# A change to a kernel

A Trainium2 kernel in Tile. Each change is traced through the code before it is run; then its result is given, and at the end why.

## The inputs

From the reference program:

~~~python
D_MODEL = 1024
BATCH = 1
SEQ = 2048
DEPTH = 1
D_MIX = D_MODEL
HEAD_DIM = 64
D_HYENA = D_MIX // 2
D_FOURIER = D_MIX - D_HYENA
N_HYENA_HEADS = D_HYENA // HEAD_DIM
N_FOURIER_GROUPS = D_FOURIER // HEAD_DIM
N_MIX_HEADS = N_HYENA_HEADS + N_FOURIER_GROUPS
D_IN_PROJ = 3 * D_HYENA + D_FOURIER
SHORT_CONV = 3
FILTER_EMB = 33
FILTER_BANDS = (FILTER_EMB - 1) // 2
FILTER_ORDER = 64
N_INNER_MLPS = 2
DECAY_FAST_PCT = 0.3
DECAY_SLOW_PCT = 1.5
DECAY_TARGET = 1e-2
N_GROUPS = 4
EXPERTS_PER_GROUP = 8
N_EXPERTS = N_GROUPS * EXPERTS_PER_GROUP
TOP_K = 2
D_EXPERT = D_MODEL // 2
MOE_BLOCK = 128
EPS = 1e-6
kernel_name = "hyena_fnet_hier_moe_block"
_drawn_inputs = setup_inputs
def setup_inputs(seed: int = 0) -> dict:
    key = jax.random.key(seed)
    ks = jax.random.split(key, 24)
    f32 = jnp.float32
    n = lambda k, shape, s: (jax.random.normal(k, shape, f32) * s)
    return {
        'x': n(ks[0], (BATCH, SEQ, D_MODEL), 1.0),
        'norm1_g': 1.0 + n(ks[1], (DEPTH, D_MODEL), 0.02),
        'w_in': n(ks[2], (DEPTH, D_MODEL, D_IN_PROJ), D_MODEL ** -0.5),
        'conv_w': n(ks[3], (DEPTH, SHORT_CONV, 3 * D_HYENA), SHORT_CONV ** -0.5),
        'conv_b': n(ks[4], (DEPTH, 3 * D_HYENA), 0.02),
        'f_w_in': n(ks[5], (DEPTH, FILTER_EMB, FILTER_ORDER), FILTER_EMB ** -0.5),
        'f_b_in': n(ks[6], (DEPTH, FILTER_ORDER), 0.1),
        'f_w_mid': n(ks[7], (DEPTH, N_INNER_MLPS, FILTER_ORDER, FILTER_ORDER), FILTER_ORDER ** -0.5),
        'f_b_mid': n(ks[8], (DEPTH, N_INNER_MLPS, FILTER_ORDER), 0.1),
        'f_freq': 1.0 + n(ks[9], (DEPTH, N_INNER_MLPS + 1, FILTER_ORDER), 0.1),
        'f_w_out': n(ks[10], (DEPTH, FILTER_ORDER, 2 * D_HYENA), FILTER_ORDER ** -0.5),
        'f_bias': n(ks[11], (DEPTH, D_HYENA), 1.0),
        'mix_g': 1.0 + n(ks[12], (DEPTH, D_MIX), 0.02),
        'w_out': n(ks[13], (DEPTH, D_MIX, D_MODEL), D_MIX ** -0.5),
        'norm2_g': 1.0 + n(ks[14], (DEPTH, D_MODEL), 0.02),
        'w_group': n(ks[15], (DEPTH, D_MODEL, N_GROUPS), D_MODEL ** -0.5),
        'b_group': n(ks[16], (DEPTH, N_GROUPS), 0.01),
        'w_router': n(ks[17], (DEPTH, N_GROUPS, D_MODEL, EXPERTS_PER_GROUP), D_MODEL ** -0.5),
        'b_router': n(ks[18], (DEPTH, N_GROUPS, EXPERTS_PER_GROUP), 0.01),
        'w_gate': n(ks[19], (DEPTH, N_EXPERTS, D_MODEL, D_EXPERT), D_MODEL ** -0.5),
        'w_up': n(ks[20], (DEPTH, N_EXPERTS, D_MODEL, D_EXPERT), D_MODEL ** -0.5),
        'w_down': n(ks[21], (DEPTH, N_EXPERTS, D_EXPERT, D_MODEL), D_EXPERT ** -0.5),
        'final_g': 1.0 + n(ks[22], (D_MODEL,), 0.02),
    }
def setup_inputs(seed=0):
    import zlib
    import numpy as np
    out = dict(_drawn_inputs(seed))
    spreads = {}
    factors = {'f_b_in': 4.553,
     'f_b_mid': 4.09,
     'f_freq': 4.988,
     'b_group': 8.0,
     'b_router': 4.119,
     'final_g': 2.823}
    for name, (base, spread) in spreads.items():
        noise = np.random.default_rng([zlib.crc32(name.encode()), seed]).standard_normal(out[name].shape)
        drawn = base * np.exp(spread * noise) if base else spread * noise
        out[name] = jnp.asarray(drawn.astype(out[name].dtype))
    for name, factor in factors.items():
        out[name] = (out[name] * factor).astype(out[name].dtype)
    return out
~~~

## The kernel

This version passes the check below. Parts that the changes do not touch are left out, as marked.

~~~python
import math
from contextlib import ExitStack
import numpy as np
import concourse.bass as bass
import concourse.tile as tile
from concourse import mybir
from concourse.masks import make_identity
F32 = mybir.dt.float32
F32R = mybir.dt.float32r
BF = mybir.dt.bfloat16
I32 = mybir.dt.int32
AF = mybir.ActivationFunctionType
ALU = mybir.AluOpType
AX = mybir.AxisListType
PSUM = bass.MemoryType.PSUM
DRAM = bass.MemoryType.DRAM
P = 128
L = 2048
D = 1024
DH = 512
NT = L // P
EPS = 1e-6
NE = 32
CAP = 160
DE = 512
DX = D + 16
MAXB = 64
NRAW = 16
NHL = 9
LOAD_AHEAD = 20
OVG = 4
OVD = 2
SKEW = (2, 3, 4)
GROUPS = {3: 4, 7: 4, 11: 4, 15: 4}
CUT_AHEAD = 6
MAGIC = 12582912.0
TWO_PI_A = 6.28125
TWO_PI_B = float(np.float32(2 * math.pi - 6.28125))
def _r11(x):
    u = np.ascontiguousarray(x, np.float32).view(np.uint32)
    return ((u + np.uint32(0x7FF) + ((u >> np.uint32(12)) & np.uint32(1))) & np.uint32(0xFFFFF000)).view(np.float32)
def _split(c):
    hi = _r11(c)
    return hi, _r11(c - hi.astype(np.float64))
def fft_tables(T):
    N = 2 * L
    r = np.arange(32)
    def first(n):
        ph = 2 * np.pi * ((n[..., None] * r) % N) / N
        w = np.stack([np.cos(ph), -np.sin(ph)], axis=-1)
        w[..., 0, 0] = 1.0
        w[..., 0, 1] = 1.0 - 2.0 * ((n // 64) % 2)
        return w.reshape(*n.shape, 64)
    g, m, a = np.arange(16), np.arange(4), np.arange(32)
    w = first(64 * a[None, :, None] + 16 * m[None, None, :] + g[:, None, None])
# ... lines 56 to 91 left out
def tables():
# ... lines 93 to 98 left out
    T = {"c_z": np.ascontiguousarray(z.T.astype(f))}
# ... lines 100 to 132 left out
    T["c_row"] = np.concatenate([np.arange(4, 0, -1), np.arange(8, 0, -1), 4096.0 * np.arange(NE), np.arange(P),
                                 np.tile(np.arange(P, CAP), 4)]).astype(f)
# ... lines 135 to 138 left out
def build(tc, I, out, dbg=None, upto=99):
    nc = tc.nc
    dbg = dbg or {}
    V, A, T, G, S = nc.vector, nc.scalar, nc.tensor, nc.gpsimd, nc.sync
    es = ExitStack()
    with es:
        dr = es.enter_context(tc.tile_pool(name="dr", bufs=1, space=DRAM))
        cp = es.enter_context(tc.tile_pool(name="cp", bufs=1))
        zT = dr.tile([L, DH], F32, name="zT")
        x0T = dr.tile([L, DH], F32, name="x0T")
        vS = dr.tile([4, P, L], F32, name="vS")
        YK = dr.tile([2 * L, DH], F32, name="YK")
        YZ = dr.tile([2 * L, DH], F32, name="YZ")
        Wp = dr.tile([4, P, 8, P], F32, name="Wp")
        RS = dr.tile([L + 1, DH], F32, name="RS")
        X2 = dr.tile([L + CAP, D], F32, name="X2")
        XR = dr.tile([L, DX], F32, name="XR")
        TAB = dr.tile([MAXB, 4], I32, name="TAB")
        ident = cp.tile([P, P], F32, name="ident")
        make_identity(nc, ident)
        ones = cp.tile([P, 1], F32, name="ones")
        G.memset(ones, 1.0)
        vecs = cp.tile([P, 72], F32, name="vecs")
        invS = cp.tile([P, 4], F32, name="invS")
        xws = cp.tile([P, 4, 4], F32, name="xws")
        def rsq(dst, src, scale, pool, n, tag):
            v = pool.tile([P, n], F32, tag=tag + "v", bufs=2, name=tag + "v")
            r = pool.tile([P, n], F32, tag=tag + "r", bufs=2, name=tag + "r")
            V.tensor_scalar(v, src, scale, EPS, op0=ALU.mult, op1=ALU.add)
            A.activation(r, v, AF.Sqrt)
            V.reciprocal(r, r)
            if n == 1:
                V.tensor_scalar(v, v, r, r, op0=ALU.mult, op1=ALU.mult)
            else:
                V.tensor_tensor(v, v, r, op=ALU.mult)
                V.tensor_tensor(v, v, r, op=ALU.mult)
            V.tensor_scalar(v, v, -0.5, 1.5, op0=ALU.mult, op1=ALU.add)
            V.tensor_tensor(dst, r, v, op=ALU.mult)
        tw = cp.tile([P, NT, 2, 2], F32, name="tw")
        code = cp.tile([P, NT, 2], F32, name="code")
        gia = cp.tile([P, NE], I32, name="gia")
        gib = cp.tile([P, NE], I32, name="gib")
        sia = cp.tile([P, NE], I32, name="sia")
        sib = cp.tile([P, NE], I32, name="sib")
        wsl = cp.tile([P, 2, NE], F32, name="wsl")
        nblk = cp.tile([1, 1], I32, name="nblk")
        cnt = cp.tile([P, NE], F32, name="cnt")
        cpt = cp.tile([P, 5], F32, name="cpt")
        rE = cp.tile([P, NE], F32, name="rE")
        ZD = dr.tile([2 * L, DH], F32, name="ZD")
        XF = dr.tile([L, D], F32, name="XF")
        with ExitStack() as e1, ExitStack() as e2:
            hp = e1.enter_context(tc.tile_pool(name="hp", bufs=1, side="right"))
            wp = e1.enter_context(tc.tile_pool(name="wp", bufs=1, side="right"))
            eb = e1.enter_context(ExitStack())
            ps = eb.enter_context(tc.tile_pool(name="ps1", bufs=1, space=PSUM))
            hhi = [hp.tile([P, 8, 512], F32R, name=f"hhi{q}") for q in range(4)]
            hlo = [hp.tile([P, 8, 512], F32R, name=f"hlo{q}") for q in range(4)]
            def psm(n="mm"):
                return ps.tile([P, 512], F32, tag="mm", bufs=3, name="psm")
            def pst():
                return ps.tile([P, 4, P], F32, tag="tr", bufs=3, name="pst")
            def psk():
                return ps.tile([P, 512], F32, tag="kg", bufs=2, name="psk")
            def psx():
                return psk()
# ... lines 205 to 207 left out
            def load_w(src):
                wr = wp.tile([P, 8, P], F32, tag="wraw", bufs=1, name="wr")
                S.dma_start(wr, src)
                wt = wp.tile([P, 2, 8, P], F32R, tag="whl", bufs=2, name="wt")
                cutg(wt[:, 0], wt[:, 1], wr)
                return wt
            def cutg(hi, lo, w):
                for d in range(8):
                    A.activation(hi[:, d, :], w[:, d, :], AF.Copy, scale=g1[:, d:d + 1])
                    V.scalar_tensor_tensor(lo[:, d, :], w[:, d, :], g1[:, d:d + 1], hi[:, d, :],
                                           op0=ALU.mult, op1=ALU.subtract)
            def win(c):
                return load_w(I["w_in"][0, :, P * c:P * c + P].rearrange("(k p) f -> p k f", p=P))
            pc = eb.enter_context(tc.tile_pool(name="pc", bufs=1))
            zero = pc.tile([P, 256], F32, name="zero")
            G.memset(zero, 0.0)
            def piece(wt, q):
                pm = psm()
                n = 0
                for d in range(8):
                    for a, b in ((0, hhi), (0, hlo), (1, hhi)):
                        T.matmul(pm, wt[:, a, d, :], b[q][:, d, :], start=n == 0, stop=n == 23)
                        n += 1
                return pm
            def conv(c, wvec, sink):
# ... lines 233 to 237 left out
                def fin(q, u):
                    cv = pc.tile([P, 512], F32, tag="cv", bufs=3, name="cv")
                    A.activation(cv, u[:, 1:513], AF.Identity, scale=wvec(1), bias=wvec(3))
                    V.scalar_tensor_tensor(cv, u[:, 0:512], wvec(0), cv, op0=ALU.mult, op1=ALU.add)
                    V.scalar_tensor_tensor(cv, u[:, 2:514], wvec(2), cv, op0=ALU.mult, op1=ALU.add)
                    sink(q, cv)
                def step(q):
                    pm = piece(wt, q)
                    while due:
                        due.pop(0)()
                    u = us[q] = pc.tile([P, 514], F32, tag="u", bufs=4, name="u")
                    A.copy(u[:, 1:513], pm)
                    if q == 0:
                        G.memset(u[:, 0:1], 0.0)
                    else:
                        prev = us.pop(q - 1)
                        G.tensor_copy(u[:, 0:1], prev[:, 512:513])
                        G.tensor_copy(prev[:, 513:514], u[:, 1:2])
                        fin(q - 1, prev)
                    if q == 3:
                        G.memset(u[:, 513:514], 0.0)
                        fin(3, us.pop(3))
                return step
            due = []
            def to_rows(src, dst):
                def f():
                    pt = pst()
                    for k in range(4):
                        T.transpose(pt[:, k, :], src[:, P * k:P * k + P], ident)
                    ts_ = pc.tile([P, 4, P], F32, tag="ts", bufs=2, name="ts_")
                    A.copy(ts_, pt)
                    A.dma_start(dst.rearrange("(i p) c -> p i c", p=P), ts_)
                due.append(f)
            vec3 = vecs[:, 0:48].rearrange("p (k c) -> p k c", c=12)
            def sinks(c):
                def wvec(k):
                    return vec3[:, k, c:c + 1]
                def vsink(q, cv):
                    S.dma_start(vS[c - 8, :, 512 * q:512 * q + 512], cv)
                def xsink(q, cv):
                    vv = pc.tile([P, 512], F32, tag="vv", bufs=2, name="vv")
                    S.dma_start(vv, vS[c - 4, :, 512 * q:512 * q + 512])
                    V.tensor_tensor(vv, cv, vv, op=ALU.mult)
                    to_rows(vv, zT[512 * q:512 * q + 512, P * (c - 4):P * (c - 3)])
                return wvec, vsink if c >= 8 else xsink
            with tc.tile_pool(name="pa", bufs=1) as pa:
                rows = pa.tile([72, P], F32, name="rows")
# ... lines 285 to 289 left out
                def h1(q):
                    xts = []
                    for o in range(4):
                        ss = pa.tile([P, 1], F32, tag="ss", bufs=4, name="ss")
                        rs = pa.tile([P, 1], F32, tag="rs", bufs=4, name="rs")
                        i = 4 * q + o
                        xt = pa.tile([P, D], F32, tag="x", bufs=8, name="xt")
# ... lines 297 to 302 left out
                    return xts
                def h2(q, xts):
                    for o, (xt, _) in enumerate(xts):
                        for h in range(2):
                            pt = pst()
                            for d in range(4):
                                T.transpose(pt[:, d, :], xt[:, P * (4 * h + d):P * (4 * h + d) + P], ident)
                            A.copy(hhi[q][:, 4 * h:4 * h + 4, P * o:P * o + P], pt)
                            V.tensor_tensor(hlo[q][:, 4 * h:4 * h + 4, P * o:P * o + P], pt,
                                            hhi[q][:, 4 * h:4 * h + 4, P * o:P * o + P], op=ALU.subtract)
# ... lines 313 to 329 left out
            pb_ = eb.enter_context(tc.tile_pool(name="pb", bufs=1, reuse_waits="tile"))
            dm = pb_.tile([P, P], F32, tag="dm", name="dm")
            S.dma_start(dm, I["c_dft"])
            def wprime(g):
                if True:
                    c0 = 3 * DH + P * g
                    for h in range(2):
                        wr = pb_.tile([P, 4, P], F32, tag="de", bufs=2, name="wr")
# ... lines 338 to 341 left out
                        wt = pb_.tile([P, 512], F32, tag="kt", bufs=2, name="wt")
# ... lines 343 to 346 left out
                        wo = pb_.tile([P, 4, P], F32, tag="yk", bufs=2, name="wo")
                        A.copy(wo, pt)
                        A.dma_start(Wp[g, :, 4 * h:4 * h + 4], wo)
            KS = {}
            def kset():
                wf = pb_.tile([P, 2, DH], F32, tag="wf", name="wf")
                G.memset(wf, 0.0)
                for w in range(2):
                    S.dma_start(wf[64 * w:64 * w + 64, w, :], I["f_w_out"][0][:, DH * w:DH * w + DH])
                acc = pb_.tile([P, DH], F32, name="acc")
                G.memset(acc, 0.0)
                KS.update(wf=wf, acc=acc)
            def ktaps(q):
# ... lines 360 to 363 left out
                kt = pb_.tile([P, DH], F32, tag="kt", bufs=2, name="kt")
                de = pb_.tile([P, DH], F32, tag="de", bufs=2, name="de")
                S.dma_start(de, I["c_decay"][q])
                V.tensor_tensor(kt, pk, de, op=ALU.mult)
                ab = pb_.tile([P, DH], F32, tag="ab", bufs=1, name="ab")
# ... lines 369 to 371 left out
            def kfirst(q, kt):
                w = pb_.tile([P, P], F32, tag="wk", bufs=2, name="wk")
                S.dma_start(w, I["c_wk"][q])
                py = psk()
                T.matmul(py, w, kt, start=True, stop=True)
                yk = pb_.tile([P, DH], F32, tag="yk", bufs=2, name="yk")
                A.copy(yk, py)
                A.dma_start(YK.rearrange("(i q) d -> q i d", q=32)[q], yk)
            def ksum(kt):
                px = psx()
                for s in range(4):
                    T.matmul(px[:, s:s + 1], KS["acc"][:, P * s:P * s + P], ones, start=True, stop=True)
                V.reciprocal(invS, px[:, 0:4])
                px = psx()
                T.matmul(px[0:1, :], ones, KS["acc"], start=True, stop=True)
                fb = pb_.tile([1, DH], F32, tag="fb", name="fb")
                S.dma_start(fb, I["f_bias"][0:1, :])
                V.tensor_tensor(fb, px[0:1, :], fb, op=ALU.mult)
                V.tensor_tensor(kt[0:1, :], kt[0:1, :], fb, op=ALU.add)
            def ufirst(g):
                z = pb_.tile([P, DH], F32, tag="kt", bufs=2, name="z")
                S.dma_start(z, zT.rearrange("(i g) c -> g i c", g=16)[g])
                w = pb_.tile([P, 256], F32, tag="wk", bufs=2, name="wu")
                S.dma_start(w, I["c_wu"][g])
                for h in range(2):
                    py = psk()
                    T.matmul(py, w[:, P * h:P * h + P], z, start=True, stop=True)
                    yz = pb_.tile([P, DH], F32, tag="yk", bufs=2, name="yz")
                    A.copy(yz, py)
                    A.dma_start(YZ.rearrange("(h q g) c -> h g q c", h=2, g=16)[h, g], yz)
            fw1 = pb_.tile([33, 64], F32, name="fw1")
            fwm = pb_.tile([P, 2, 64], F32, name="fwm")
            fbv = pb_.tile([P, 3], F32, name="fbv")
            ffv = pb_.tile([P, 3], F32, name="ffv")
            fl = pb_.tile([P, 1024], F32, tag="wf", name="fl")
            def feats(l):
                for c in range(2):
                    cs = slice(512 * c, 512 * c + 512)
                    ag = pb_.tile([P, 512], F32, tag="kt", bufs=2, name="ag")
                    kk = pb_.tile([P, 512], F32, tag="de", bufs=2, name="kk")
                    pm = psk()
                    for h in range(2):
                        o = slice(64 * h, 64 * h + 64)
                        if l == 0:
                            zt, src = pb_.tile([33, 512], F32, tag="yk", bufs=2, name="zt"), zts[c, h]
# ... lines 417 to 442 left out
            feat = pb_.tile([P, L], F32, name="feat")
            def spread():
                for h in range(2):
                    V.tensor_copy(feat[0:64, 1024 * h:1024 * h + 1024], fl[64 * h:64 * h + 64, :])
                V.memset(feat[64:128, 0:1], 0.0)
                V.tensor_copy(feat[64:128, 1:1024], fl[64:128, 1023:0:-1])
                V.tensor_copy(feat[64:128, 1024:1025], fl[64:128, 0:1])
                V.tensor_copy(feat[64:128, 1025:2048], fl[0:64, 1023:0:-1])
# ... lines 451 to 479 left out
                def x0sink(q, cv, s=s):
                    to_rows(cv, x0T[512 * q:512 * q + 512, P * s:P * s + P])
# ... lines 482 to 491 left out
            fp = e2.enter_context(tc.tile_pool(name="fp", bufs=1, reuse_waits="tile"))
            ps = e2.enter_context(tc.tile_pool(name="ps2", bufs=1, space=PSUM, reuse_waits="tile"))
            sgn = fp.tile([P, 5], F32, name="sgn")
            S.dma_start(sgn, I["c_p"])
            su = fp.tile([P, 2, 2, 192], F32R, name="su")
            sk = fp.tile([P, 2, 2, 256], F32R, name="sk")
            si = fp.tile([P, 2, 2, P], F32R, name="si")
            for x, n in ((su, "c_su"), (sk, "c_sk"), (si, "c_si")):
                G.dma_start(x, I[n].rearrange("x p h c -> p x h c"))
            def spectrum_in(src, n, e):
                y = fp.tile([P, DH], F32, tag="yraw", bufs=3, name="y")
                S.dma_start(y, src[P * n:P * n + P, :])
                yh = fp.tile([P, DH], F32R, tag="yh", bufs=3, name="yh")
                yl = fp.tile([P, DH], F32R, tag="yl", bufs=3, name="yl")
                A.copy(yh, y)
                e.tensor_tensor(yl, y, yh, op=ALU.subtract)
                return yh, yl
            def prod(o, w, xh, xl):
                for n, (a, b) in enumerate(((0, xh), (0, xl), (1, xh))):
                    T.matmul(o, w(a), b, start=n == 0, stop=n == 2)
            def residue(n):
# ... lines 513 to 515 left out
                kp = ps.tile([P, 2, DH], F32, tag="K", bufs=1, name="kp")
                up = ps.tile([P, 2, DH], F32, tag="U", bufs=1, name="up")
# ... lines 518 to 521 left out
                ks = fp.tile([P, 2, DH], F32, tag="ks", bufs=1, name="ks")
                A.copy(ks, kp)
                t1 = fp.tile([P, DH], F32, tag="t1", bufs=2, name="t1")
                t2 = fp.tile([P, DH], F32, tag="t2", bufs=1, name="t2")
# ... lines 526 to 528 left out
                ph = fp.tile([P, DH], F32R, tag="ph", bufs=2, name="ph")
                pl = fp.tile([P, DH], F32R, tag="pl", bufs=2, name="pl")
                A.copy(ph, t1)
                V.tensor_tensor(pl, t1, ph, op=ALU.subtract)
                zp = ps.tile([P, DH], F32, tag="Z", bufs=2, name="zp")
                prod(zp, lambda a: si[:, r, a, :], ph, pl)
                zs = fp.tile([P, DH], F32, tag="zs", bufs=2, name="zs")
# ... lines 536 to 538 left out
            def j0(i, h):
                return res < min(NT * h + i + 3, 29)
# ... lines 541 to 543 left out
            for h in range(2):
                wh = wp.tile([P, 8, 256], F32R, tag="whl", bufs=2, name="wh")
                wl = wp.tile([P, 8, 256], F32R, tag="whl", bufs=2, name="wl")
                for g in range(2):
                    wr = wp.tile([P, 8, P], F32, tag="wraw", bufs=1, name="wr")
                    S.dma_start(wr, Wp[2 * h + g])
                    cutg(wh[:, :, P * g:P * g + P], wl[:, :, P * g:P * g + P], wr)
                for i in range(NT):
                    q, o = divmod(i, 4)
                    pm = ps.tile([P, 256], F32, tag="mm", bufs=2, name="pm")
# ... lines 554 to 558 left out
                    rt = fp.tile([P, 256], F32, tag="rt", bufs=2, name="rt")
# ... lines 560 to 585 left out
        def load(n):
            e, m, c = seq[n]
            w = mw.tile([P, 1024], F32, tag="wr", bufs=NRAW, name="w")
            src = I[names[m]][0, e]
            if m < 2:
                S.dma_start(w.rearrange("p (k f) -> p k f", k=2),
                            src[256 * c:256 * c + 256, :].rearrange("(k p) f -> p k f", p=P))
            else:
                S.dma_start(w, src[P * c:P * c + P, :])
            raws[n] = w
        xg_ = {}
        def gather(e):
            xg = mw.tile([P, DX], F32, tag="xg", bufs=2, name="xg")
            xo = mw.tile([32, DX], F32, tag="xo", bufs=2, name="xo")
            G.indirect_dma_start(xg, None, XR, bass.IndirectOffsetOnAxis(ap=gia[:, e:e + 1], axis=0))
            G.indirect_dma_start(xo, None, XR, bass.IndirectOffsetOnAxis(ap=gib[0:32, e:e + 1], axis=0))
            xg_[e] = (xg, xo)
        with ExitStack() as e3:
            gp = e3.enter_context(tc.tile_pool(name="gp", bufs=1, reuse_waits="tile"))
            ps = e3.enter_context(tc.tile_pool(name="ps3", bufs=1, space=PSUM, reuse_waits="tile"))
            def pst():
                return ps.tile([P, 4, P], F32, tag="tr", bufs=2, name="pst")
            def ps1(tag):
                return ps.tile([P, 512], F32, tag="EO", bufs=2, name="ps" + tag)
            def wout(pool, c, wh, wl, k):
                wr = pool.tile([P, D], F32, tag="wor", bufs=2, name="wr")
                S.dma_start(wr, I["c_wout"][P * c:P * c + P, :])
                g = vecs[:, 48 + c:49 + c]
                A.activation(wh[:, k, :], wr, AF.Copy, scale=g)
                V.scalar_tensor_tensor(wl[:, k, :], wr, g, wh[:, k, :], op0=ALU.mult, op1=ALU.subtract)
            def headnorm(pool, y, n=P):
                sq = pool.tile([P, 8, 64], F32, tag="sq", bufs=1, name="sq")
                ss = pool.tile([P, 8], F32, tag="hss", bufs=2, name="hss")
                rs = pool.tile([P, 8], F32, tag="hrs", bufs=2, name="hrs")
                if n < P:
                    V.memset(ss, 1.0)
                A.activation(sq[:n], y, AF.Square)
                V.tensor_reduce(ss[:n], sq[:n], axis=AX.X, op=ALU.add)
                rsq(rs, ss, 1.0 / 64, pool, 8, "h")
                V.tensor_tensor(y, y, rs[:n].unsqueeze(2).to_broadcast([n, 8, 64]), op=ALU.mult)
            def split_T(pool, y, rev=False):
                pt = pst()
                for c in range(4):
                    T.transpose(pt[:, c, :], y[:, P * c:P * c + P], ident)
                yh = pool.tile([P, 4, P], F32R, tag="yTh", bufs=3, name="yTh")
                yl = pool.tile([P, 4, P], F32R, tag="yTl", bufs=3, name="yTl")
                oh = yh[:, :, ::-1] if rev else yh
                ol = yl[:, :, ::-1] if rev else yl
                A.copy(oh, pt)
                V.tensor_tensor(ol, pt, oh, op=ALU.subtract)
                return yh, yl
            def mix(yh, yl, wh, wl, h):
                pd = ps.tile([P, 512], F32, tag="D", bufs=4, name="psd")
                n = 0
                for c in range(4):
                    for a, b in ((yh, wh), (yh, wl), (yl, wh)):
                        T.matmul(pd, a[:, c, :], b[:, c, 512 * h:512 * h + 512], start=n == 0, stop=n == 11)
                        n += 1
                return pd
            lg = gp.tile([P, NT, 36], F32, name="lg")
            wq = e3.enter_context(tc.tile_pool(name="wq", bufs=1, reuse_waits="tile"))
            whh = wq.tile([P, 4, D], F32R, name="whh")
            whl = wq.tile([P, 4, D], F32R, name="whl")
            dq = e3.enter_context(tc.tile_pool(name="dq", bufs=1, reuse_waits="tile"))
            def rows(t, o):
                return t.rearrange("(i g) d -> g i d", g=NT)[o]
            def d1(o):
                xo = dq.tile([P, DH], F32, tag="xo", bufs=3, name="xo")
                S.dma_start(xo, rows(x0T, o))
                zd = dq.tile([P, 2, DH], F32, tag="zd", bufs=2, name="zd")
                for v in range(2):
                    S.dma_start(zd[64 * v:64 * v + 64], ZD.rearrange("(c g v m) d -> g v c m d", g=16, v=2, m=2)[o, v])
                wi = dq.tile([P, 2, P], F32, tag="wi", bufs=2, name="wi")
# ... lines 659 to 662 left out
                y = dq.tile([P, 8, 64], F32, tag="y", bufs=4, name="y")
# ... lines 664 to 667 left out
            with tc.tile_pool(name="fo", bufs=1, side="right", reuse_waits="tile") as fo:
                wfh = fo.tile([P, 4, D], F32R, name="wfh")
                wfl = fo.tile([P, 4, D], F32R, name="wfl")
                for c in range(4):
                    wout(fo, 4 + c, wfh, wfl, c)
                abh = fo.tile([P, 2, 4, 512], F32R, name="abh")
                abl = fo.tile([P, 2, 4, 512], F32R, name="abl")
                alt = fo.tile([P, 4], F32, name="alt")
                S.dma_start(alt, I["c_alt"])
                altr = fo.tile([1, P], F32, name="altr")
                S.dma_start(altr, I["c_altr"])
                mif = fo.tile([P, 8], F32, name="mif")
                S.dma_start(mif, I["c_mirror"])
                mir = fo.tile([P, 8], I32, name="mir")
                V.tensor_copy(mir, mif)
                def v4(x):
                    return x.rearrange("p (g c) -> p g c", g=4)
                h5 = [fo.tile([1, 512], F32, tag="rr%d" % k, bufs=1, name="h5") for k in range(2)]
                S.dma_start(h5[0], RS[512:513, :])
                S.dma_start(h5[1], RS[1536:1537, :])
                mid = fo.tile([1, 512], F32, name="mid")
                V.tensor_tensor(v4(mid[:, 0:264]), v4(h5[0])[:, :, 0:66], v4(h5[1])[:, :, 0:66], op=ALU.add)
                V.tensor_tensor(v4(mid[:, 264:512]), v4(h5[0])[:, :, 66:128], v4(h5[1])[:, :, 66:128], op=ALU.subtract)
                def pseo():
                    return ps.tile([P, 512], F32, tag="EO", bufs=2, name="pseo")
                pn = pseo()
                for t in range(4):
                    if t % 2:
                        rx = [fo.tile([P, 2, 512], F32, tag="xt", bufs=2, name="rx") for _ in range(2)]
                        rr = [rx[k // 2][:, k % 2] for k in range(4)]
                    else:
                        rr = [fo.tile([P, 512], F32, tag="rr%d" % k, bufs=1, name="rr%d" % k) for k in range(4)]
# ... lines 700 to 703 left out
                    pq = fo.tile([P, 2, 512], F32, tag="pq", bufs=1, name="pq")
# ... lines 705 to 708 left out
                    fd = fo.tile([P, 2, 512], F32, tag="fd", bufs=1, name="fd")
# ... lines 710 to 717 left out
                ynq = fo.tile([1, 8, 64], F32, name="ynq")
# ... lines 719 to 722 left out
                def bins(n):
                    par = n // 4
                    cs = fo.tile([P, 2, 2, 4, P], F32R, tag="cs", bufs=2, name="cs")
                    G.dma_start(cs, I["c_ldft"][n])
                    pe = pseo()
                    for c, sl in ((0, slice(0, 264)), (1, slice(264, 512))):
                        seq = [(h, x, t) for t in range(4) for h, x in ((0, abh), (0, abl), (1, abh))]
                        for k, (h, x, t) in enumerate(seq):
                            T.matmul(pe[:, sl], cs[:, c, h, t, :], x[:, par, t, sl], start=k == 0, stop=c != par and k == 11)
                        if c == par:
                            T.matmul(pe[:, sl], altr, mid[:, sl], start=False, stop=True)
                    return pe
                def heads(n, pe):
                    osb = fo.tile([P, 8, 31], F32, tag="osb", bufs=1, name="osb")
                    A.copy(osb, pe[:, 264:512].rearrange("p (g m) -> p g m", g=8))
                    e8 = pe[:, 0:264].rearrange("p (g m) -> p g m", g=8)
                    ya = fo.tile([P, 8, 64], F32, tag="ya", bufs=2, name="ya")
                    yb = fo.tile([P, 8, 64], F32, tag="yb", bufs=2, name="yb")
# ... lines 741 to 750 left out
                def outs(n, yT):
                    par, j = divmod(n, 4)
                    for x in range(2):
                        pds = [mix(*yT[x], wfh, wfl, h) for h in range(2)]
                        xt = fo.tile([P, D], F32, tag="xt", bufs=2, name="xt")
# ... lines 756 to 781 left out
            mw = e6.enter_context(tc.tile_pool(name="mw", bufs=1, side="right", reuse_waits="tile"))
            with tc.tile_pool(name="pd", bufs=1, reuse_waits="tile") as pd_:
                wr_ = pd_.tile([P, 8, 36], F32, name="wr_")
# ... lines 785 to 788 left out
                br = pd_.tile([P, 36], F32, name="br")
                S.dma_start(br[:, 0:4], I["b_group"][0].partition_broadcast(P))
                S.dma_start(br[:, 4:36], I["b_router"][0].rearrange("g e -> (g e)").partition_broadcast(P))
                t5 = gp.tile([P, NT, 2, 5], BF, name="t5")
                tok = pd_.tile([P, 3, NT], F32, name="tok")
# ... lines 794 to 798 left out
                crow = gp.tile([P, 44 + 2 * P], F32, name="crow")
                S.dma_start(crow, I["c_row"].partition_broadcast(P))
                r4, r8 = crow[:, 0:4], crow[:, 4:12]
                slots = gp.tile([P, 2 * P], BF, name="slots")
# ... lines 803 to 805 left out
                trf = pd_.tile([P, P], F32, name="trf")
                S.dma_start(trf, I["c_tri"])
                tri = gp.tile([P, P], BF, name="tri")
                V.tensor_copy(tri, trf)
                onem = gp.tile([P, P], BF, name="onem")
                G.memset(onem, 1.0)
                acc = gp.tile([P, NT + 1, NE], BF, name="acc")
                G.memset(acc[:, 0, :], 0.0)
                lst = gp.tile([P, 2, 5, NE], F32, name="lst")
                G.memset(lst, 0.0)
                def route(o0, n):
                    def tl(shape, tag, dt=F32):
                        return pd_.tile([P, n, *shape], dt, tag="r" + tag, bufs=1, name="r" + tag)
                    def first(src, w, rev, tag):
                        mx = tl([1], tag + "m")
                        hot = tl([w], tag)
                        V.tensor_reduce(mx, src, axis=AX.X, op=ALU.max)
                        V.tensor_tensor(hot, src, mx.to_broadcast([P, n, w]), op=ALU.is_equal)
                        V.tensor_tensor(hot, hot, rev.unsqueeze(1).to_broadcast([P, n, w]), op=ALU.mult)
                        m2 = tl([1], tag + "n")
                        V.tensor_reduce(m2, hot, axis=AX.X, op=ALU.max)
                        V.tensor_tensor(hot, hot, m2.to_broadcast([P, n, w]), op=ALU.is_equal)
                        return mx, hot
# ... lines 829 to 879 left out
                    for j, k in jk:
                        q = pd_.tile([P, 2 * P], BF, tag="rq", bufs=12, name="rq")
# ... lines 882 to 892 left out
                    if o0 + n == NT:
# ... lines 894 to 897 left out
                        for u, x in enumerate((sia, sib)):
                            fr = pd_.tile([P, NE], F32, tag="fr", bufs=2, name="fr")
# ... lines 900 to 909 left out
                def d2(o, yT):
                    xf = pd_.tile([P, DX], F32, tag="xf", bufs=4, name="xf")
# ... lines 912 to 917 left out
                    ss = pd_.tile([P, 1], F32, tag="ss", bufs=2, name="ss")
                    jk = pd_.tile([P, D], F32, tag="jk", bufs=1, name="jk")
# ... lines 920 to 923 left out
                def d3(o, xf):
                    hT = pd_.tile([P, 8, P], F32, tag="hT", bufs=2, name="hT")
# ... lines 926 to 955 left out
            if "x2" in dbg:
                S.dma_start(dbg["x2"], X2[0:L])
                S.dma_start(dbg["lg"], lg)
        if upto <= 3:
            return
        with ExitStack() as e4:
            mp = e4.enter_context(tc.tile_pool(name="mp", bufs=1, reuse_waits="tile"))
            ps = e4.enter_context(tc.tile_pool(name="ps4", bufs=1, space=PSUM, reuse_waits="tile"))
            def cut(n):
                h = mp.tile([P, 1024], F32R, tag="wh", bufs=NHL, name="h")
                l = mp.tile([P, 1024], F32R, tag="wl", bufs=NHL, name="l")
                A.copy(h, raws[n])
                V.tensor_tensor(l, raws[n], h, op=ALU.subtract)
                hl[n] = (h, l)
            done = [NRAW, 0, 0]
            def take():
                n = done[2]
                done[2] += 1
                while done[0] < min(len(seq), n + 1 + LOAD_AHEAD):
                    load(done[0])
                    done[0] += 1
                while done[1] < min(len(seq), n + 1 + CUT_AHEAD):
                    cut(done[1])
                    done[1] += 1
                return hl.pop(n), raws.pop(n)
            def pstr():
                return ps.tile([P, 512], F32, tag="tr", bufs=2, name="pstr")
            g2b = mp.tile([P, D], F32, name="g2b")
            S.dma_start(g2b, I["norm2_g"][0].partition_broadcast(P))
            X4 = X2.rearrange("t (q c) -> (t q) c", q=4)
            xT, ss_, sT = {}, {}, {}
            def table():
                ct = mp.tile([P, 6, NE], F32, name="ct")
                cti = mp.tile([P, NE], I32, name="cti")
                V.tensor_scalar(ct[:, 0], cnt, -float(CAP), 0.0, op0=ALU.add, op1=ALU.max)
                V.tensor_scalar(cti, ct[:, 0], 127.0, None, op0=ALU.add)
                V.tensor_scalar(cti, cti, 7, None, op0=ALU.logical_shift_right)
                V.tensor_copy(ct[:, 1], cti)
                cur, nxt = 1, 2
                for k in (1, 2, 4, 8, 16):
                    V.tensor_copy(ct[:, nxt, 0:k], ct[:, cur, 0:k])
                    V.tensor_tensor(ct[:, nxt, k:], ct[:, cur, k:], ct[:, cur, :NE - k], op=ALU.add)
                    cur, nxt = nxt, 3 - nxt if cur != 3 else nxt
                    nxt = 1 if cur == 2 else 2
                cum = ct[:, cur]
                V.tensor_copy(nblk, cum[0:1, NE - 1:NE])
                tb = mp.tile([P, 8], F32, name="tb")
                V.tensor_tensor(ct[:, 3], cum, cpt[:, 0:1].to_broadcast([P, NE]), op=ALU.is_le)
                V.tensor_reduce(tb[:, 0:1], ct[:, 3], axis=AX.X, op=ALU.add)
                V.tensor_tensor(ct[:, 4], ct[:, 3], cum, op=ALU.mult)
                V.tensor_reduce(tb[:, 1:2], ct[:, 4], axis=AX.X, op=ALU.max)
                V.tensor_tensor(tb[:, 1:2], cpt[:, 0:1], tb[:, 1:2], op=ALU.subtract)
                V.tensor_scalar(tb[:, 1:2], tb[:, 1:2], 128.0, None, op0=ALU.mult)
                V.tensor_scalar(tb[:, 0:1], tb[:, 0:1], float(NE - 1), None, op0=ALU.min)
                V.tensor_scalar(tb[:, 1:2], tb[:, 1:2], float(CAP), None, op0=ALU.add)
                V.scalar_tensor_tensor(tb[:, 1:2], tb[:, 0:1], 4096.0, tb[:, 1:2], op0=ALU.mult, op1=ALU.add)
                tbi = mp.tile([P, 4], I32, name="tbi")
                V.memset(tbi, 0)
                V.tensor_copy(tbi[:, 0:2], tb[:, 0:2])
                S.dma_start(TAB, tbi[0:MAXB])
            def norm(e):
                for x, n in zip(xg_[e], (P, 32)):
                    V.scalar_tensor_tensor(x[:, 0:D], x[:, 0:D], x[:, D:D + 1], g2b[:n], op0=ALU.mult, op1=ALU.mult)
            def turn(e):
                xg, xo = xg_.pop(e)
                xh = mp.tile([P, 8, P], F32R, tag="xh", bufs=2, name="xh")
                xl = mp.tile([P, 8, P], F32R, tag="xl", bufs=2, name="xl")
                xot = mp.tile([P, 8, 32], F32, tag="xot", bufs=2, name="xot")
# ... lines 1024 to 1034 left out
            def gate_up(e):
                xh, xl, xot = xT.pop(e)
                pa = ps.tile([P, 2, 512], F32, tag="au", bufs=1, name="pa")
                po = ps.tile([P, 512], F32, tag="po", bufs=2, name="po")
# ... lines 1039 to 1057 left out
                so = mp.tile([64, 256], F32, tag="so", bufs=1, name="so")
                sa = mp.tile([64, 512], F32, tag="sa", bufs=1, name="sa")
                s = mp.tile([P, 512], F32, tag="s", bufs=2, name="s")
# ... lines 1061 to 1067 left out
            def turn_s(e):
                s, so = ss_.pop(e)
                sh = mp.tile([P, 4, P], F32R, tag="sh", bufs=2, name="sh")
                sl = mp.tile([P, 4, P], F32R, tag="sl", bufs=2, name="sl")
                sot = mp.tile([P, P], F32, tag="sot", bufs=2, name="sot")
# ... lines 1073 to 1082 left out
            def down(e, mid):
                sh, sl, sot = sT.pop(e)
                py = ps.tile([P, 2, 512], F32, tag="y", bufs=1, name="py")
                po2 = ps.tile([P, 512], F32, tag="po", bufs=2, name="po2")
# ... lines 1087 to 1103 left out
                yt = mp.tile([P, D], F32, tag="yt", bufs=2, name="yt")
                A.activation(yt, py.rearrange("p a b -> p (a b)"), AF.Copy, scale=wsl[:, 0, e:e + 1])
                yo = mp.tile([P, 256], F32, tag="yo", bufs=2, name="yo")
# ... lines 1107 to 1109 left out
            def between(e):
                if e < NE:
                    turn_s(e)
                if e + 1 < NE:
                    turn(e + 1)
                if e + 2 < NE:
                    norm(e + 2)
                if e + 3 < NE:
                    gather(e + 3)
# ... lines 1119 to 1122 left out
            for e in range(NE + 1):
                if e < NE:
                    gate_up(e)
                if e:
                    down(e - 1, lambda e=e: between(e))
                else:
                    between(0)
                if e == 1:
                    table()
        e6.close()
        with ExitStack() as e5:
            lp = e5.enter_context(tc.tile_pool(name="lp", bufs=1))
            ps = e5.enter_context(tc.tile_pool(name="ps5", bufs=1, space=PSUM))
            slots = lp.tile([P, P], F32, name="slots")
            S.dma_start(slots, I["c_row"][44:44 + P].partition_broadcast(P))
            g2b = lp.tile([P, D], F32, name="g2b")
            S.dma_start(g2b, I["norm2_g"][0].partition_broadcast(P))
            nb = nc.values_load(nblk[0:1, 0:1], min_val=0, max_val=MAXB)
            with tc.For_i(0, nb, 1) as i:
                tbl = lp.tile([P, 4], I32, name="tbl")
                S.dma_start(tbl, TAB[bass.ds(i, 1), :].partition_broadcast(P).rearrange("p a b -> p (a b)"))
                ev = nc.values_load(tbl[0:1, 0:1], min_val=0, max_val=NE - 1)
                bf = lp.tile([P, 1], F32, name="bf")
                V.tensor_copy(bf, tbl[:, 1:2])
                cd = lp.tile([P, NT, 2], F32, name="cd")
                V.tensor_scalar(cd, code, bf, None, op0=ALU.subtract)
                pv = ps.tile([P, 512], F32, tag="tr", name="pv")
                for o in range(NT):
                    for k in range(2):
                        q = lp.tile([P, P], F32, tag="q", bufs=2, name="q")
                        V.tensor_scalar(q, slots, cd[:, o, k:k + 1], None, op0=ALU.is_equal)
                        T.matmul(pv[:, 0:2], q, tw[:, o, k, :], start=o == 0 and k == 0, stop=o == NT - 1 and k == 1)
                vf = lp.tile([P, 2], F32, name="vf")
                V.tensor_copy(vf, pv[:, 0:2])
                gi = lp.tile([P, 1], I32, name="gi")
                V.tensor_scalar(gi, vf[:, 0:1], -1.0, 0.0, op0=ALU.add, op1=ALU.max)
                fr = lp.tile([P, 1], F32, name="fr")
                V.tensor_scalar(fr, vf[:, 0:1], 0.0, cpt[:, 1:2], op0=ALU.is_equal, op1=ALU.mult)
                di = lp.tile([P, 1], I32, name="di")
                V.scalar_tensor_tensor(di, vf[:, 0:1], -1.0, fr, op0=ALU.add, op1=ALU.add)
                xg = lp.tile([P, DX], F32, name="xg")
# ... lines 1164 to 1166 left out
                for n, w in enumerate(("w_gate", "w_up", "w_down")):
                    f = I[w].shape[3]
                    wt = lp.tile([P, 4096], F32, tag="w%d" % n, name="wt")
# ... lines 1170 to 1172 left out
                xt = lp.tile([P, 8, P], F32, name="xt")
                for h in range(2):
                    pt = ps.tile([P, 4, P], F32, tag="tr", name="pt")
# ... lines 1176 to 1178 left out
                pa = ps.tile([P, 2, 512], F32, tag="au", name="pa")
                for n in range(2):
                    for d in range(8):
                        T.matmul(pa[:, n, :], xt[:, d, :], ws[n][:, 512 * d:512 * d + 512], start=d == 0, stop=d == 7)
                s = lp.tile([P, 512], F32, name="s")
                A.activation(s, pa[:, 0, :], AF.Silu)
                V.tensor_tensor(s, s, pa[:, 1, :], op=ALU.mult)
                st = lp.tile([P, 4, P], F32, name="st")
                pt = ps.tile([P, 4, P], F32, tag="tr", name="pt")
# ... lines 1188 to 1190 left out
                py = ps.tile([P, 2, 512], F32, tag="y", name="py")
# ... lines 1192 to 1195 left out
                yt = lp.tile([P, D], F32, name="yt")
                A.activation(yt, py.rearrange("p a b -> p (a b)"), AF.Copy, scale=vf[:, 1:2])
                G.indirect_dma_start(X2, bass.IndirectOffsetOnAxis(ap=di, axis=0), yt, None, compute_op=ALU.add)
        with tc.tile_pool(name="oq", bufs=1) as oq:
            fgb = oq.tile([P, D], F32, name="fgb")
            S.dma_start(fgb, I["final_g"].partition_broadcast(P))
            for o in range(NT):
                xt = oq.tile([P, D], F32, tag="xt", bufs=NT, name="xt")
                S.dma_start(xt, X2[P * o:P * o + P, :])
                jk = oq.tile([P, D], F32, tag="jk", name="jk")
                ss = oq.tile([P, 1], F32, tag="ss", bufs=3, name="ss")
                rs = oq.tile([P, 1], F32, tag="rs", bufs=3, name="rs")
                A.activation(jk, xt, AF.Square, accum_out=ss)
                rsq(rs, ss, 1.0 / D, oq, 1, "q")
                V.scalar_tensor_tensor(xt, xt, rs, fgb, op0=ALU.mult, op1=ALU.mult)
                A.dma_start(out[0, P * o:P * o + P, :], xt)
INS = ["x", "norm1_g", "w_in", "conv_w", "conv_b", "f_w_in", "f_b_in", "f_w_mid", "f_b_mid", "f_freq", "f_w_out",
       "f_bias", "mix_g", "w_out", "norm2_g", "w_group", "b_group", "w_router", "b_router", "w_gate", "w_up",
       "w_down", "final_g"]
def perm():
    m = np.arange(D)
    for g in range(8):
        o = DH + 64 * g
        m[o + 33:o + 64] = o + 64 - np.arange(1, 32)
    return m
def arrays(inputs):
    a = {k: np.ascontiguousarray(np.asarray(inputs[k])) for k in INS}
    a.update(tables())
    m = perm()
    a["c_mixg"] = np.ascontiguousarray(a.pop("mix_g")[0][m])
    a["c_wout"] = np.ascontiguousarray(a.pop("w_out")[0][m])
    return a
def kernel(**inputs):
    import concourse.bacc as bacc
    from concourse.bass_utils import run_bass_kernel_spmd
    nc = bacc.Bacc("TRN2", target_bir_lowering=False, num_devices=1)
    arr = arrays(inputs)
    I = {k: nc.dram_tensor("in_" + k, v.shape, mybir.dt.from_np(v.dtype), kind="ExternalInput").ap() for k, v in arr.items()}
    out = nc.dram_tensor("out_y", (1, L, D), F32, kind="ExternalOutput").ap()
    with tile.TileContext(nc) as tc:
        build(tc, I, out)
    r = run_bass_kernel_spmd(nc, [{"in_" + k: v for k, v in arr.items()}], core_ids=[0])
    return r.results[0]["out_y"]
~~~

## The check

Each version is built for the chip and then run in the instruction-level simulator with its race detector on. The run must end, and the outputs must be finite and agree with the reference within bounds. A version can fail by a data race, a semaphore race, a deadlock, NaN or inf, wrong values, a read of memory that it has not written, or a refusal by the build. The simulator fills memory that was never written with NaN and refuses most reads of bytes that still belong to an earlier tile. Tile gives a tile its slot at its first write; tiles of one tag take their slots in the order in which the code first writes them, while other ready work may be reordered; a deadlock over slots is found when the kernel is built. The race detector takes semaphore waits and drains, with what follows from them, as order. Queue order serves between TensorE's matmuls and transposes, except in the row-tile case below; on another engine it does not order a compute instruction's write after an earlier compute instruction's read, whatever the distance. It also counts as data races, when nothing orders them, two engines on one PSUM bank and 32-partition quadrant, reads included; two matmuls from different row tiles of one tiling mode into one bank and quadrant; and two Pool instructions in which different Q7 cores both read or both write the same 16 partitions, the cores being counted from each operand's start partition. A wait on an engine's compute instruction covers its earlier compute instructions. Most reads of SBUF or PSUM bytes last written under another tensor's name are refused, padding included.

## Change 1, to the kernel above

~~~diff
--- before.py
+++ after.py
@@ -26,13 +26,14 @@
 DX = D + 16
 MAXB = 64
 NRAW = 16
-NHL = 9
+NHL = 8
 LOAD_AHEAD = 20
 OVG = 4
 OVD = 2
 SKEW = (2, 3, 4)
 GROUPS = {3: 4, 7: 4, 11: 4, 15: 4}
 CUT_AHEAD = 6
+LAST = 3
 MAGIC = 12582912.0
 TWO_PI_A = 6.28125
 TWO_PI_B = float(np.float32(2 * math.pi - 6.28125))
@@ -971,6 +972,8 @@
             def take():
                 n = done[2]
                 done[2] += 1
+                if ends:
+                    ends.pop(0)()
                 while done[0] < min(len(seq), n + 1 + LOAD_AHEAD):
                     load(done[0])
                     done[0] += 1
@@ -984,6 +987,54 @@
             S.dma_start(g2b, I["norm2_g"][0].partition_broadcast(P))
             X4 = X2.rearrange("t (q c) -> (t q) c", q=4)
             xT, ss_, sT = {}, {}, {}
+            ends = []
+            fgb = mp.tile([P, D], F32, name="fgb")
+            S.dma_start(fgb, I["final_g"].partition_broadcast(P))
+            xts, fss = {}, {}
+            def square(x, ss):
+                jk = mp.tile([P, D], F32, tag="jk", name="jk")
+                A.activation(jk[:x.shape[0]], x, AF.Square, accum_out=ss)
+            def bulk():
+                groups = [(0, 5), (5, 5), (10, 6)]
+                of = {o: g for g in groups for o in range(g[0], g[0] + g[1])}
+                scales = []
+                def read(o):
+                    xts[o] = mw.tile([P, D], F32, tag="wr", bufs=NRAW, name="xt")
+                    S.dma_start(xts[o], X2[P * o:P * o + P, :])
+                def sq(o):
+                    g, n = of[o]
+                    if o == g:
+                        fss[g] = mp.tile([P, n], F32, tag="fss%d" % g, name="fss"), mp.tile([P, n], F32, tag="frs%d" % g, name="frs")
+                    square(xts[o], fss[g][0][:, o - g:o - g + 1])
+                    if o == g + n - 1:
+                        rsq(fss[g][1], fss[g][0], 1.0 / D, mp, n, "q%d" % n)
+                        scales.extend(range(g, g + n))
+                def scale(o):
+                    g, n = of[o]
+                    x = xts.pop(o)
+                    V.scalar_tensor_tensor(x, x, fss[g][1][:, o - g:o - g + 1], fgb, op0=ALU.mult, op1=ALU.mult)
+                    S.dma_start(out[0, P * o:P * o + P, :], x)
+                def step(k):
+                    if k < NT:
+                        read(k)
+                    if 0 <= k - 5 < NT:
+                        sq(k - 5)
+                    if scales:
+                        scale(scales.pop(0))
+                    if k == 27:
+                        while scales:
+                            scale(scales.pop(0))
+                return [lambda k=k: step(k) for k in range(28)]
+            def again(x, n, rows):
+                G.indirect_dma_start(x[:n, 0:D], None, X2, bass.IndirectOffsetOnAxis(ap=rows, axis=0))
+                ss = mp.tile([P, 1], F32, tag="ass", bufs=2, name="ass")
+                rs = mp.tile([P, 1], F32, tag="ars", bufs=2, name="ars")
+                if n < P:
+                    G.memset(ss, 1.0)
+                square(x[:n, 0:D], ss[:n])
+                rsq(rs, ss, 1.0 / D, mp, 1, "qa")
+                V.scalar_tensor_tensor(x[:n, 0:D], x[:n, 0:D], rs[:n], fgb[:n], op0=ALU.mult, op1=ALU.mult)
+                G.indirect_dma_start(out[0], bass.IndirectOffsetOnAxis(ap=rows, axis=0), x[:n, 0:D], None)
             def table():
                 ct = mp.tile([P, 6, NE], F32, name="ct")
                 cti = mp.tile([P, NE], I32, name="cti")
@@ -1129,6 +1180,18 @@
                     between(0)
                 if e == 1:
                     table()
+                if e == NE - LAST:
+                    ends.extend(bulk())
+            while ends:
+                ends.pop(0)()
+            for e in range(NE - LAST, NE):
+                x = mw.tile([P, DX], F32, tag="xg", bufs=2, name="xa")
+                again(x, P, gia[:, e:e + 1])
+            ia = mp.tile([P, 1], I32, name="ia")
+            for k in range(LAST):
+                V.tensor_copy(ia[32 * k:32 * k + 32], gib[32 * k:32 * k + 32, NE - LAST + k:NE - LAST + k + 1])
+            x = mw.tile([P, DX], F32, tag="xg", bufs=2, name="xa")
+            again(x, 32 * LAST, ia[0:32 * LAST])
         e6.close()
         with ExitStack() as e5:
             lp = e5.enter_context(tc.tile_pool(name="lp", bufs=1))
@@ -1137,6 +1200,8 @@
             S.dma_start(slots, I["c_row"][44:44 + P].partition_broadcast(P))
             g2b = lp.tile([P, D], F32, name="g2b")
             S.dma_start(g2b, I["norm2_g"][0].partition_broadcast(P))
+            fgb = lp.tile([P, D], F32, name="fgb")
+            S.dma_start(fgb, I["final_g"].partition_broadcast(P))
             nb = nc.values_load(nblk[0:1, 0:1], min_val=0, max_val=MAXB)
             with tc.For_i(0, nb, 1) as i:
                 tbl = lp.tile([P, 4], I32, name="tbl")
@@ -1196,19 +1261,14 @@
                 yt = lp.tile([P, D], F32, name="yt")
                 A.activation(yt, py.rearrange("p a b -> p (a b)"), AF.Copy, scale=vf[:, 1:2])
                 G.indirect_dma_start(X2, bass.IndirectOffsetOnAxis(ap=di, axis=0), yt, None, compute_op=ALU.add)
-        with tc.tile_pool(name="oq", bufs=1) as oq:
-            fgb = oq.tile([P, D], F32, name="fgb")
-            S.dma_start(fgb, I["final_g"].partition_broadcast(P))
-            for o in range(NT):
-                xt = oq.tile([P, D], F32, tag="xt", bufs=NT, name="xt")
-                S.dma_start(xt, X2[P * o:P * o + P, :])
-                jk = oq.tile([P, D], F32, tag="jk", name="jk")
-                ss = oq.tile([P, 1], F32, tag="ss", bufs=3, name="ss")
-                rs = oq.tile([P, 1], F32, tag="rs", bufs=3, name="rs")
-                A.activation(jk, xt, AF.Square, accum_out=ss)
-                rsq(rs, ss, 1.0 / D, oq, 1, "q")
-                V.scalar_tensor_tensor(xt, xt, rs, fgb, op0=ALU.mult, op1=ALU.mult)
-                A.dma_start(out[0, P * o:P * o + P, :], xt)
+                xe = lp.tile([P, D], F32, name="xe")
+                G.indirect_dma_start(xe, None, X2, bass.IndirectOffsetOnAxis(ap=gi, axis=0))
+                ss = lp.tile([P, 1], F32, name="ss")
+                rs = lp.tile([P, 1], F32, name="rs")
+                A.activation(yt, xe, AF.Square, accum_out=ss)
+                rsq(rs, ss, 1.0 / D, lp, 1, "q")
+                V.scalar_tensor_tensor(xe, xe, rs, fgb, op0=ALU.mult, op1=ALU.mult)
+                G.indirect_dma_start(out[0], bass.IndirectOffsetOnAxis(ap=gi, axis=0), xe, None)
 INS = ["x", "norm1_g", "w_in", "conv_w", "conv_b", "f_w_in", "f_b_in", "f_w_mid", "f_b_mid", "f_freq", "f_w_out",
        "f_bias", "mix_g", "w_out", "norm2_g", "w_group", "b_group", "w_router", "b_router", "w_gate", "w_up",
        "w_down", "final_g"]
~~~

### Trace

1. The hunks, in order.
- Constants: `NHL` goes from 9 to 8 (tags `wh`, `wl` in `mp`) and `LAST = 3` is new.
- `take`: pops and runs one closure from `ends` before its loads and cuts.
- `mp` gains `fgb`, `jk`, `fss*`, `frs*`, `ass`, `ars` and the `rsq` scratch tags. `bulk` puts 16 [P, D] tiles on tag `wr` of `mw`. `again` gathers from `X2` and scatters to `out[0]`.
- Expert loop: `bulk` is armed after e == 29. After the loop come three `again` calls on `gia`, then `ia` [P, 1] I32 and one `again` over 96 rows, with the tiles on tag `xg`.
- `lp` gains `fgb`, and the loop body gains `xe`, `ss`, `rs`, a gather, a norm and a scatter. The pool `oq` and its final pass are removed.

2. Number of takes. `load` gives gate and up 256-row chunks (4 each) and down 128-row chunks (4), so 12 per expert and 384 in all. After iteration 29 there remain gate_up(30), down(29), gate_up(31), down(30) and down(31), which is 8+4+8+4+4 = 28. `bulk` returns 28 closures, so k = 0 falls on take 356 and k = 27 on take 383. The bodies of gate_up and down are partly left out; if the count differed, `while ends` would drain the rest. `ends` is assigned before any take runs.

3. Steps by hand. k = 0 reads tile 0. k = 5 squares tile 0 into `fss[0]`. k = 9 squares tile 4, runs `rsq` with n = 5 and scales tile 0. Tiles 1 to 4 are scaled at k = 10 to 13. k = 14 closes group 5 and scales 5 to 9 at 14 to 18. k = 20 squares tile 15 with n = 6 and scales 10 to 15 at 20 to 25. All 16 row tiles are written out, and every `fss` column is written before `rsq` reads it.

4. Does tag `wr` deadlock? Before take 356, loads reach 375 and cuts reach 361, so 14 raws are uncut. The order of first writes is xt0, L376, xt1, L377, ..., xt7, L383, xt8, ..., xt15. At k = 1 the code position of L377 needs at least 14 + 1 + 2 = 17 live tiles against 16 slots, so L377 waits for the last read of raw 363, in the matmuls of take 363. That read does not need L377. In the worst case L383 beside xt0 to xt7 needs live raws down to 8, so raws through 375 released, after the matmuls of take 375 in gate_up(31). Cut 375 needs an `h` slot, so with 8 slots the matmuls of take 367, in down(29). Those use weights already loaded. No cycle there.

5. Does the DRAM order of `X2` close a cycle? The scatter of expert 29 writes `X2` after reads xt0 to about xt11 in code, so it waits for them. Those reads need slots, freed after the matmuls above and by scaling tiles 0 to 4, which needs xt0 to xt4 only. xt12 onward follow scatter 29, and no weight load follows xt8 in the tag. `yt` has 2 buffers, so down(31) needs scatter 29, which needs xt11 and nothing later. No cycle.

6. Is `NHL = 8` enough by itself? Take n cuts through n + 6, so 7 tiles are in flight; with two held, take n + 1 cuts n + 7, making 8. More held tiles only delay a later cut, which no matmul on the held tiles needs. Even all 8 takes of a gate_up held together fit 8 slots. The grouping under `OVG` is in lines left out, so the exact number held is not shown.

7. Space, in bytes per partition. `mw`: 65536 + 8320 + 8320 = 82176. Old `mp`: `wh`/`wl` 73728, `g2b` 4096, table tiles 960, `xh`/`xl` 16384, `xot` 2048, `so` 1024, `sa` 2048, `s` 4096, `sh`/`sl` 8192, `sot` 1024, `yt` 8192, `yo` 2048, sum 123840. `cp` is about 2400. Total 208416. The change removes 8192 and adds `fgb` and `jk`, 8192, plus 23 small buffers, 736 if each takes 32 bytes. New total 209152 against 212992 (224 − 16 KiB, as the Trainium skill's SBUF page accounts it). It fits on the printed tiles.

8. Are all stale rows redone? Bulk reads start after down(28) in code, so they contain experts 0 to 28 and perhaps some of 29 to 31. `again` covers `gia` columns 29, 30 and 31, and `ia` covers their slots 128 to 159. `again` gathers from `X2` after every printed down call, so it takes final sums. Tokens past CAP are redone in the dynamic loop.

9. Are `gib` rows 32 to 95 valid? The old gather reads only `gib[0:32]`. `c_row` carries `np.tile(np.arange(P, CAP), 4)`, and `slots` has 2·P columns, so the second 128 list rows repeat slots 128 to 159 four times. Block k on partitions 32k then holds the same 32 tokens. The `gib` write itself is in route, left out. The `ia` copies keep partitions 0, 32 and 64 in place; rows 96 to 127 are not read.

10. Empty slots. In the dynamic loop `gi` is max(v − 1, 0), so an empty slot names token 0; `gia` presumably does likewise, in omitted lines. One scatter to `out` may therefore repeat row 0. The Trainium skill's DMA page says that with a repeated plain-copy index one writer's data stays. Every duplicate gathered the same `X2` row 0 and carries the same norm, so the value is right. The accumulating scatter uses `di`, with separate spare rows, and is unchanged.

11. `again` with n = 96: `G.memset(ss, 1.0)` fills rows 96 to 127 before `rsq` reads all 128, and accum_out writes `ss[:96]`. `jk[:96]`, `rs[:96]` and `fgb[:96]` match x. `jk` is only written. ScalarE and VectorE operands are all SBUF and the gathers sit on GpSimd. Legal.

12. Order on `out`. Bulk stores on the SP queue write all rows, then Pool scatters rewrite some. Queue placement gives no completion order, so the write-after-write wait has to come from Tile's access tracking; Tile issues all semaphores, and these are overlapping accesses to one named tensor. `out` is an external AP rather than a pool tile, which is the one place where tracking is not shown in the code. Previously every output row was written once. Nothing printed shows such a wait missing.

13. Dynamic loop: `xe` is gathered after the accumulating scatter to `X2`, an overlap in one tensor. `A.activation(yt, xe, ...)` rewrites `yt` after that scatter reads it, a tracked anti-dependency. The back edge drains every engine. A later block for the same token rewrites the full sum. The `lp` `fgb` is loaded before the loop. If nb is 0, the results of `again` stand. Removing `oq` takes away only its own waits.

14. Weighing: no certain fault appears. The riskiest new access is the scatter `G.indirect_dma_start(out[0], ...)` over rows that `S.dma_start(out[0, ...], x)` wrote, closed by Tile's write-after-write dependency on `out`. If that failed it would be a data race. Next come the unseen rows of `gib` and the hold count under 8 slots. The forecast is that the version passes.

Verdict before the run: it passes the check (chance of passing: 77 in 100).

### Result

The version passed the check.

## Why change 1 passed

A near version read memory that it had not written, or went out of bounds:

~~~text
RuntimeError: Attempt to read data for sbuf tensor ass_18351 (id: 3221) accessed memory that's potentially conflicting with
  - ass_18307 (line 1030, 
~~~

From that version to this one:

~~~diff
--- before.py
+++ after.py
@@ -1030,4 +1030,6 @@
                 ss = mp.tile([P, 1], F32, tag="ass", bufs=2, name="ass")
                 rs = mp.tile([P, 1], F32, tag="ars", bufs=2, name="ars")
+                if n < P:
+                    G.memset(ss, 1.0)
                 square(x[:n, 0:D], ss[:n])
                 rsq(rs, ss, 1.0 / D, mp, 1, "qa")
~~~

The place that broke most easily is the last call, `again(x, 32 * LAST, ia[0:32 * LAST])`, with n = 96. `square(x[:n, 0:D], ss[:n])` writes the sums of 96 partitions only, while `rsq(rs, ss, 1.0 / D, mp, 1, "qa")` reads all 128 of `ss` in its first `V.tensor_scalar(v, src, scale, EPS, ...)`. The lines `if n < P:` and `G.memset(ss, 1.0)` give partitions 96 to 127 a value under this tile's own name.

The near version lacks exactly those two lines. Its message says that a read of `ass_18351` met bytes potentially conflicting with `ass_18307`. The tag `ass` has two buffers and `again` runs four times, so the fourth `ss` takes a used slot, likely that of the second call, whose full-height sums remain in partitions 96 to 127. The check's rule, confirmed by the message, refuses most reads of bytes last written under another tensor's name, this one included. The unused rows never reach the output, since the final multiply takes `rs[:n]`.

The other risk, late scatters to `out[0]` over rows stored by `bulk`, ran without a race report; Tile's tracking of accesses is what orders them.

On a chip. No chip run of this version is shown, and a pass in the simulator leaves that open.

The trace in hindsight. The forecast was right. Step 11 decided it: it names the memset of `ss` and the read of all 128 rows, though it does not mention the reused slot. Its "fills rows 96 to 127" holds: the memset covers all 128 rows, and the square then rewrites 0 to 95. Step 4's count holds: 375 − 361 = 14 uncut raws. Step 7's sum recounts to 82176 + 123840 + 2400 = 208416, with `cp` only estimated. Steps 9 and 10 rested partly on left-out lines of route, and step 6 left the hold count open. The pass settles, for the checker, the doubts over slots, space, `gib` rows and the order on `out`.

To carry over. When a helper written for full tiles is called with fewer partitions, check that every partition its inner calls read is written under the new tile's name, above all where a rotating tag reuses a slot.
